# A change to a kernel

A Trainium2 kernel in Tile. Each change is traced through the code before it is run; then its result is given, and at the end why.

## The inputs

From the reference program:

~~~python
D_MODEL = 1024
BATCH = 1
SEQ = 128
DEPTH = 1
DEC_BATCH = 1
DEC_SEQ = 1024
PAST_LEN = 128
GRID_W = 64
HEAD_DIM = 64
ATTN_WIDTH = D_MODEL // 2
N_Q_HEADS = ATTN_WIDTH // HEAD_DIM
N_KV_HEADS = N_Q_HEADS // 4
KV_GROUP = N_Q_HEADS // N_KV_HEADS
AXIS_DIM = HEAD_DIM // 2
ROPE_THETA = 10000.0
ATTN_SCALE = HEAD_DIM ** -0.5
Q_BLOCK = 128
MLSTM_WIDTH = D_MODEL - ATTN_WIDTH
MLSTM_HEADS = 4
MLSTM_DK = MLSTM_WIDTH // MLSTM_HEADS
MLSTM_DV = MLSTM_DK
CHUNK = 128
D_FF = -(-8 * D_MODEL // (3 * 256)) * 256
EPS = 1e-6
F32 = jnp.float32
SPLIT_WIDTHS = [N_Q_HEADS * HEAD_DIM, N_KV_HEADS * HEAD_DIM, N_KV_HEADS * HEAD_DIM,
                MLSTM_WIDTH, MLSTM_WIDTH, MLSTM_WIDTH, MLSTM_WIDTH, 4 * MLSTM_HEADS]
N_IN = sum(SPLIT_WIDTHS)
SPLIT_POINTS = [int(v) for v in np.cumsum(SPLIT_WIDTHS)[:-1]]
kernel_name = 'hybrid_gqa_mlstm_diffusion_step'
_drawn_inputs = setup_inputs
def setup_inputs(seed: int = 0) -> dict:
    key = jax.random.key(seed)
    ks = jax.random.split(key, 24)
    nrm = lambda k, shape, s=1.0: jax.random.normal(k, shape, F32) * s
    base_gate = jnp.array([0.0, 1.0, 0.0, 1.0], F32)[:, None] * jnp.linspace(3.0, 6.0, MLSTM_HEADS, dtype=F32)[None, :]
    return {
        'x_prompt': nrm(ks[0], (BATCH, SEQ, D_MODEL)),
        'x_sample': nrm(ks[1], (DEC_BATCH, DEC_SEQ, D_MODEL)),
        'cache_k': nrm(ks[2], (DEC_BATCH, DEPTH, PAST_LEN, N_KV_HEADS, HEAD_DIM)),
        'cache_v': nrm(ks[3], (DEC_BATCH, DEPTH, PAST_LEN, N_KV_HEADS, HEAD_DIM)),
        'state_C': nrm(ks[4], (DEC_BATCH, DEPTH, 2, MLSTM_HEADS, MLSTM_DK, MLSTM_DV), 0.1),
        'state_n': nrm(ks[5], (DEC_BATCH, DEPTH, 2, MLSTM_HEADS, MLSTM_DK), 0.1),
        'state_m': nrm(ks[6], (DEC_BATCH, DEPTH, 2, MLSTM_HEADS), 0.5),
        'c': nrm(ks[7], (DEC_BATCH, D_MODEL)),
        'c_ctx': nrm(ks[8], (D_MODEL,)),
        'w_ada': nrm(ks[9], (DEPTH, D_MODEL, 6 * D_MODEL), 0.5 * D_MODEL ** -0.5),
        'b_ada': nrm(ks[10], (DEPTH, 6 * D_MODEL), 0.02),
        'norm1_w': 1.0 + nrm(ks[11], (DEPTH, D_MODEL), 0.05),
        'w_in': nrm(ks[12], (DEPTH, D_MODEL, N_IN), D_MODEL ** -0.5),
        'gate_bias': base_gate + nrm(ks[13], (DEPTH, 4, MLSTM_HEADS), 0.1),
        'q_norm_w': 1.0 + nrm(ks[14], (DEPTH, HEAD_DIM), 0.05),
        'k_norm_w': 1.0 + nrm(ks[15], (DEPTH, HEAD_DIM), 0.05),
        'mlstm_norm_w': 1.0 + nrm(ks[16], (DEPTH, MLSTM_WIDTH), 0.05),
        'w_out': nrm(ks[17], (DEPTH, D_MODEL, D_MODEL), D_MODEL ** -0.5),
        'norm2_w': 1.0 + nrm(ks[18], (DEPTH, D_MODEL), 0.05),
        'w_gu': nrm(ks[19], (DEPTH, D_MODEL, 2 * D_FF), D_MODEL ** -0.5),
        'w_down': nrm(ks[20], (DEPTH, D_FF, D_MODEL), D_FF ** -0.5),
        'final_norm_w': 1.0 + nrm(ks[21], (D_MODEL,), 0.05),
    }
def setup_inputs(seed=0):
    import zlib
    import numpy as np
    out = dict(_drawn_inputs(seed))
    spreads = {}
    factors = {'cache_k': 8.0,
     'cache_v': 8.0,
     'state_C': 8.0,
     'state_n': 8.0,
     'state_m': 8.0,
     'q_norm_w': 8.0,
     'mlstm_norm_w': 8.0,
     'norm2_w': 3.832}
    for name, (base, spread) in spreads.items():
        noise = np.random.default_rng([zlib.crc32(name.encode()), seed]).standard_normal(out[name].shape)
        drawn = base * np.exp(spread * noise) if base else spread * noise
        out[name] = __import__('jax').numpy.asarray(drawn.astype(out[name].dtype))
    for name, factor in factors.items():
        out[name] = (out[name] * factor).astype(out[name].dtype)
    return out
~~~

## The kernel

This version passes the check below. Parts that the changes do not touch are left out, as marked.

~~~python
import math
from contextlib import ExitStack, nullcontext
import concourse.bass as bass
import concourse.tile as tile
from concourse import mybir
from concourse._compat import with_exitstack
F32 = mybir.dt.float32
F32R = mybir.dt.float32r
F16 = mybir.dt.float16
BF16 = mybir.dt.bfloat16
I32 = mybir.dt.int32
AF = mybir.ActivationFunctionType
ALU = mybir.AluOpType
AX = mybir.AxisListType
PSUM = bass.MemoryType.PSUM
DRAM = bass.MemoryType.DRAM
P = 128
D = 1024
KD = D // P
# ... lines 20 to 23 left out
NKV = 2
HD = 64
NH = 4
N_IN = 2832
D_FF = 2816
NF = D_FF // P
EPS = 1e-6
CB = 3
# ... lines 32 to 38 stand in the diff
PAIRS = [(0, 1), (2, 3), (4,), (5, 6), (7, 8)]
NG = 3
CSB = 20
SINGLES = [(b,) for b in range(NB)]
DOWNWARD = [(0,)] + [(b,) for b in range(NB - 1, 0, -1)]
@with_exitstack
def hybrid_step(ctx: ExitStack, tc: tile.TileContext, I: dict, O: dict):
    nc = tc.nc
    mm = nc.tensor.matmul
# ... lines 48 to 50 left out
    dma = nc.sync.dma_start
# ... lines 52 to 54 left out
    def nm(s):
        uid[0] += 1
        return f"{s}_{uid[0]}"
    def weave(main, side, n_main, n_side):
        due = 0.0
        for units in main:
            due += n_side / n_main * (units or 1)
            while due >= 1.0:
                next(side, None)
                due -= 1.0
    def emit(gen):
        for _ in gen:
            pass
# ... lines 68 to 83 left out
    w_down = I["w_down"][0]
    cp = ctx.enter_context(tc.tile_pool(name="cp", bufs=1, reuse_waits="tile"))
    rowp = ctx.enter_context(tc.tile_pool(name="rowp", bufs=1, reuse_waits="tile"))
    wp = ctx.enter_context(tc.tile_pool(name="wpi", bufs=1, reuse_waits="tile"))
    drp = ctx.enter_context(tc.tile_pool(name="drp", bufs=1, space=DRAM, reuse_waits="tile"))
    es_b = ExitStack()
    psum = {"mm": es_b.enter_context(tc.tile_pool(name="pB", bufs=4, space=PSUM, reuse_waits="tile"))}
    turn_of = [0]
    def bank():
        turn_of[0] += 1
        at = psum["mm"] if "mm1" not in psum or turn_of[0] % 4 else psum["mm1"]
        return at.tile([P, 512], F32, name=nm("mm"), tag="mm")
    q_d = [drp.tile([P, 512], F32, name=f"q_d{b}") for b in range(NB)]
    hm_d = [drp.tile([P, NH, CT] if c else [CT, 512], F32, name=f"hm_d{c}") for c in range(NCH)]
    g_d = drp.tile([2, 2, D], F32, name="g_d")
    o_d = [drp.tile([P, 512], F32, name=f"o_d{i}") for i in range(2 * CB)]
    x1_d = [drp.tile([P, D], F32, name=f"x1_d{i}") for i in range(CB)]
# ... lines 101 to 104 left out
    def bc(ap, axis, shape):
        return ap.unsqueeze(axis).to_broadcast(shape)
    def rsqrt(tp, ss, n, inv, cap=16, plus=EPS):
        v = tp.tile([P, cap], F32, name=nm("rv"), tag="rv", bufs=2)[:, :n]
        y = tp.tile([P, cap], F32, name=nm("ry"), tag="ry", bufs=2)[:, :n]
        t = tp.tile([P, cap], F32, name=nm("rt"), tag="rt", bufs=2)[:, :n]
        h = tp.tile([P, cap], I32, name=nm("rh"), tag="rh", bufs=2)[:, :n]
        dve.tensor_scalar(out=v, in0=ss, scalar1=inv, scalar2=plus, op0=ALU.mult, op1=ALU.add)
        dve.tensor_scalar(out=h, in0=v.bitcast(I32), scalar1=1, scalar2=None, op0=ALU.logical_shift_right)
        dve.tensor_scalar(out=y.bitcast(I32), in0=h, scalar1=-1, scalar2=0x5F3759DF, op0=ALU.mult, op1=ALU.add)
        for _ in range(3):
# ... lines 116 to 119 left out
    def sub(out, full, hi, eng):
        (dve if eng == "dve" else pool).tensor_tensor(out=out, in0=full, in1=hi, op=ALU.subtract)
    loaded = {"n": 0}
    homes = {}
    raw_tags = ["iraw1"]
    piece_tags = ["wl", "ipair1", "ipair0", "wq", "iraw0"]
    def raw_tile():
        loaded["raw"] = (loaded.get("raw", -1) + 1) % (2 * len(raw_tags))
        return wp.tile([P, 1024], F32, name=nm("raw"), tag=raw_tags[loaded["raw"] // 2], bufs=2)
    def load_piece(srcs, shape, raw=None, own=None, tally=None):
        a, b = shape
        n = a * b
        def view(t):
            return t[:, :n].rearrange("p (a b) -> p a b", b=b)
        raw = raw_tile() if raw is None else raw
        if not own:
            loaded["n"] = (loaded["n"] + 1) % len(piece_tags)
            tag = piece_tags[loaded["n"]]
            at = homes.get(tag, wp)
            own = [at.tile([P, 1024], F32R, name=nm(t), tag=tag, bufs=2) for t in ("whi", "wlo")]
        hi, lo = own
        for part, ap_ in srcs:
            loaded["piece"] = dma(part(view(raw)), ap_).ins
# ... lines 143 to 150 stand in the diff
    def behind(key):
        return tc.issue_after(loaded[key]) if key in loaded else nullcontext()
    def powers(v, n):
        v = v[0:n]
        dve.tensor_scalar(out=v[:, 0:1], in0=v[:, 0:1], scalar1=2.0 ** -16, scalar2=None, op0=ALU.max)
# ... lines 156 to 166 stand in the diff
        mm(ps[:, 0:2], one, v[:, 2:4], start=True, stop=True)
        dve.tensor_copy(out, ps[:, 0:2])
        yield
    class Scaled:
        def __init__(self, srcs, shape, raws=None):
            self.srcs, self.shape, self.raws = srcs, shape, raws
        def ready(self):
            a, b = self.shape
            n = self.n = a * b
            raws = self.raws or [wp.tile([P, 1024], F32, name=nm("iraw"), tag=f"iraw{j // 2}", bufs=2) for j, _ in enumerate(self.srcs)]
            self.raws = raws
            for raw, src in zip(raws, self.srcs):
                for part, ap_ in src:
                    dma(part(raw[:, :n].rearrange("p (a b) -> p a b", b=b)), ap_)
            yield
            t = gp.tile([P, 20], F32, name=nm("isc"), tag="isc", bufs=3)
            for j, raw in enumerate(raws):
                for i in range(2):
                    with behind("evac"):
                        act(jkw[:, 0 : n // 2], raw[:, i * n // 2 : (i + 1) * n // 2], AF.Abs, accum_out=t[:, 12 + 2 * j + i : 13 + 2 * j + i])
                yield
            dve.tensor_reduce(out=t[:, 4:5], in_=t[:, 12:20], axis=AX.X, op=ALU.max)
            yield from power_scale(gp, one1, t[:, 4:5], t[:, 6:8])
            self.t, self.scale = t, t[:, 6:7]
# ... lines 191 to 196 left out
        def pairs(self, dve_every=2):
            out = []
            n, b = self.n, self.shape[1]
            for j, raw in enumerate(self.raws):
                w = wp.tile([P, 2, 1024], F16, name=nm("ipair"), tag=f"ipair{j // 2}", bufs=2)
                hi, lo = w[:, 0, :n], w[:, 1, :n]
                if j % dve_every == 0:
                    act(hi, raw[:, :n], AF.Copy, scale=self.scale)
                    dve.scalar_tensor_tensor(out=lo, in0=raw[:, :n], scalar=self.scale, in1=hi, op0=ALU.mult, op1=ALU.subtract)
                else:
                    act(raw[:, :n], raw[:, :n], AF.Copy, scale=self.scale)
                    nc.scalar.copy(hi, raw[:, :n])
                    sub(lo, raw[:, :n], hi, "dve")
                out.append(tuple(v.rearrange("p (a b) -> p a b", b=b) for v in (hi, lo)))
            return out
        def part(self, tiles, cs):
            b = self.shape[1]
            for j, (raw, w) in enumerate(zip(self.raws, tiles)):
                hi, lo, v = (t.rearrange("p (a b) -> p a b", b=b)[:, :, cs] for t in (w[:, 0], w[:, 1], raw))
                if j % 2 == 0 or cs.start == 0:
                    act(hi, v, AF.Copy, scale=self.scale)
                    dve.scalar_tensor_tensor(out=lo, in0=v, scalar=self.scale, in1=hi, op0=ALU.mult, op1=ALU.subtract)
                else:
                    act(v, v, AF.Copy, scale=self.scale)
                    nc.scalar.copy(hi, v)
                    sub(lo, v, hi, "dve")
# ... lines 223 to 254 left out
    p0 = es0.enter_context(tc.tile_pool(name="p0", bufs=1, reuse_waits="tile"))
# ... lines 256 to 265 left out
    x3 = [p0.tile([P, CB, D], F32, name=f"x3_{c}") for c in range(NCH)]
# ... lines 267 to 282 left out
    ps = bank()
# ... lines 284 to 286 left out
    ps = bank()
# ... lines 288 to 292 left out
    act(thc, cT, AF.Tanh, scale=0.5)
# ... lines 294 to 315 left out
    def strip_products(ps, k, silp, rows, turn=0):
# ... lines 317 to 319 left out
        ps = new()
# ... lines 321 to 323 left out
    def normalise(c):
        ssx = p0.tile([P, CB], F32, name=f"ssx{c}")
        for i in range(CB):
            jk = p0.tile([P, D], BF16, name=nm("jk"), tag="jk", bufs=2)
# ... lines 328 to 362 left out
    hT = [(hTp if c < 2 else rowp).tile([P, 2, KD, CT], F16, name=f"hT{c}", tag=f"hT{c}" if c < 2 else "b4") for c in range(NCH)]
# ... lines 364 to 381 left out
    def ada_rest(ns, silp, new_a4, new_part, new_row, early=2, whole=False, store=dma):
        def rows_of(n, j, q, half):
            a4 = new_a4()
            lo = n * D + j * 512 + q * 256
# ... lines 386 to 389 left out
        for u, (n, j, q, half) in enumerate(units):
# ... lines 391 to 408 left out
            lo = n * D + j * 512
# ... lines 410 to 431 left out
    def linear_tok(pieces, c0, n, evac, groups=PAIRS, new=bankA):
        for grp in groups:
            banks = [new() for _ in grp]
            for k in range(KD):
                wh, wl = pieces[k // 2]
                for ps, b in zip(banks, grp):
                    c, i = divmod(b, CB)
                    sl = slice(i * P, (i + 1) * P)
# ... lines 440 to 446 left out
    def evac_kvg(b, ps):
# ... lines 448 to 450 left out
        for t in range(2):
            g4, b4 = (v.rearrange("p (d t h) -> p d t h", d=2, t=2)[:, :, t] for v in (ps[:, 256:272], gbias))
            dve.scalar_tensor_tensor(out=Gv[:, :, t, 4 * b : 4 * b + 4], in0=g4, scalar=kvg.inv, in1=b4, op0=ALU.mult, op1=ALU.add)
    def features(c):
        v = x3[c].rearrange("p b (k x) -> p k b x", k=KD)
        hh, hl = (t[c].rearrange("p k (b x) -> p k b x", b=CB) for t in (hTh, hTl))
# ... lines 457 to 481 left out
    mlp = es1.enter_context(tc.tile_pool(name="mlp", bufs=1, reuse_waits="tile"))
    mwh = mlp.tile([P, 512], F32, name="mwh")
    for tag, shape, bufs, dt in (("hm", [P, NB, P], 2, F32), ("ssh", [P, NB], 2, F32), ("nu", [P, 2, P + 1], 4, F32), ("it", [P, 2, P + 1], 3, F32),
                                 ("dn", [P, 2], 3, F32), ("jkh", [P, P], 1, BF16), ("sd", [P, 2, P], 4, F32), ("dt", [P, 2, P], 4, F32),
                                 ("so", [P, P], 9, F32), ("va", [P, P + 1], 9, F32), ("kT", [P, P], 9, F32), ("th", [P, P], 1, F32),
                                 ("kt", [P, P], 2, F32), ("wv", [P, 2, P + 1], 2, F32), ("c0f", [P, P + 1], 2, F32), ("c0b", [P, P + 1], 2, F32),
                                 ("cs", [P, P + 1], CSB, F32), ("qTm", [P, NCH * CT], 2, F32)):
        mlp.tile(shape, dt, name=f"lay_{tag}", tag=tag, bufs=bufs)
    def gate_work(mlp):
        def g1(name, dt=F32, rows=P):
            return mlp.tile([P, P + 1], dt, name=name, tag="cs", bufs=CSB)[0:rows, 0:P]
        one = g1("one")
# ... lines 494 to 505 left out
        ps = bank()
# ... lines 507 to 514 left out
        act(ga, ga, AF.Exp, scale=-1.0)
        dve.tensor_scalar(out=gb_, in0=ga, scalar1=1.0, scalar2=None, op0=ALU.add)
        act(gc, gb_, AF.Ln)
        act(gd, gc, AF.Exp, scale=-1.0)
# ... lines 519 to 534 left out
        for _ in range(10):
            yield
        ps = bank()
        transpose(ps[0:1, 0:P], ends[:, 0:1])
        transpose(ps[0:1, P : 2 * P], ends[:, 1:2])
        be, ae = g1("be", rows=1), g1("ae", rows=1)
# ... lines 541 to 570 left out
        for _ in range(8):
            yield
        ps = bank()
# ... lines 574 to 597 left out
        for _ in range(6):
            yield
        ps = bank()
# ... lines 601 to 604 left out
    def norm_rope(qp, cc, ss, x, nb, nh, w, rb):
# ... lines 606 to 618 left out
        t2 = qp.tile([P, 1024], F32, name=nm("nr1"), tag="nr0", bufs=1)[:, 0 : n * HD].rearrange("p (b h d) -> p b h d", b=nb, d=HD)
# ... lines 620 to 642 left out
        for _ in range(3):
            yield
        ps = bank()
# ... lines 646 to 652 left out
        for _ in range(4):
            yield
        ps = bank()
# ... lines 656 to 659 left out
        held = {}
# ... lines 661 to 683 left out
    def head_project(h, st):
        along = 1 if h == NH - 1 else 0
        w = groups_in[h + 1]
        pieces = [tuple(v.rearrange("p (a b) -> p a b", b=4 * P) for v in (t[:, 0], t[:, 1])) for t in head_w]
# ... lines 688 to 741 left out
        def q_group(cs):
            banks = [bankA() for _ in cs]
            for k in range(KD):
                wh, wl = pieces[k // 2]
# ... lines 746 to 758 left out
        for i, _ in enumerate(linear_tok(pieces, P, 3 * P, evac, DOWNWARD if along else SINGLES)):
# ... lines 760 to 766 left out
    def head_mlstm(h, st):
# ... lines 768 to 770 left out
            dve.scalar_tensor_tensor(out=st["raw"][b], in0=states[d, b], scalar=decb[:, col : col + 1], in1=st["raw"][b],
                                     op0=ALU.mult, op1=ALU.add)
# ... lines 773 to 806 left out
        for b in range(NB):
# ... lines 808 to 810 left out
            _, va, so = blocks[b]
# ... lines 812 to 840 left out
            jk = mlp.tile([P, P], BF16, name=nm("jkh"), tag="jkh", bufs=1)
# ... lines 842 to 868 left out
    qp = es_r.enter_context(tc.tile_pool(name="qp", bufs=1, side="right", reuse_waits="tile"))
# ... lines 870 to 888 left out
    def key_stacks():
        for grp in ((0, 1, 2, 3), (4, 5, 6, 7), (8, 9)):
# ... lines 891 to 895 left out
            for kv in range(NKV):
# ... lines 897 to 899 left out
                hi = kst[kv][own, 0, cs]
# ... lines 901 to 937 left out
    ap2 = es_att.enter_context(tc.tile_pool(name="ap2", bufs=1, side="right", reuse_waits="tile"))
    es_ps = ExitStack()
    psum["S"] = es_ps.enter_context(tc.tile_pool(name="pS", bufs=1, space=PSUM, reuse_waits="tile"))
    es_d = ExitStack()
    for name, bufs in (("mm", 3), ("wi", 2)):
        psum[name] = (es_ps if name == "mm" else es_d).enter_context(tc.tile_pool(name="p" + name, bufs=bufs, space=PSUM, reuse_waits="tile"))
    def attention(c, oT, done, ha=200, hv=200, spill=None):
        late = []
        for i in range(CB):
            b = c * CB + i
            nk = 1 if b == 0 else NB
            with hot(ha):
# ... lines 950 to 952 left out
                flat = qr.rearrange("p h d -> p (h d)")
# ... lines 954 to 964 left out
            for h in range(NQ):
# ... lines 966 to 998 left out
                if h % 2 == 1:
                    def values(phT=phT, plT=plT, kv=kv, nk=nk, b=b, i=i, j=h // 2):
                        if j == 0:
                            oT.append(new_oT() if spill is None else ap2.tile([P, 4, P], F32, name=nm("oS"), tag="oS", bufs=1))
# ... lines 1003 to 1039 left out
            kept[n] = (xg, fp)[n].tile([P, 512], F32, name=nm("gl"), tag="gl", bufs=1)
            dma(kept[n], g_d[idx, 1:2, cs].to_broadcast([P, 512]))
        gl = kept[n]
        gx = xg.tile([P, 512], F32, name=nm("gx"), tag="gx", bufs=1)
        dma(gx, g_d[idx, 0:1, cs].to_broadcast([P, 512]))
        return lambda b: gx if b == 0 else gl
    nt2 = [3]
    def t2():
        return ft.tile([P, 512], F32, name=nm("t2"), tag="t2", bufs=nt2[0])
    def add_gated(x1, ps, g, n, eng=dve):
# ... lines 1050 to 1053 left out
    def three_blocks(lhs, pieces, nk, done):
        for grp in ((0,), (1, 2)):
            banks = [bank() for _ in grp]
            for k in range(nk):
                wh, wl = pieces[k // 2]
# ... lines 1059 to 1067 left out
    def out_pieces(half, n, raw=None):
        pieces = []
        for j in range(2):
            r0 = half * 512 + 2 * j * P
            rows = w_out[r0 : r0 + 2 * P, n * 512 : (n + 1) * 512].rearrange("(a p) n -> p a n", p=P)
# ... lines 1073 to 1077 left out
            gl = xg.tile([P, 512], F32, name=nm("gl"), tag=("gl", "gx")[n], bufs=1)
# ... lines 1079 to 1084 left out
            gl = xe.tile([P, 512], F32, name=nm("hmr"), tag="hmr", bufs=2)
# ... lines 1086 to 1088 left out
    def out_block(ws, n, th, tl):
        ps = bank()
        for k in range(4):
            wh = ws[n][k // 2][0]
# ... lines 1093 to 1098 left out
    def prefill(cur, nxt):
# ... lines 1100 to 1104 left out
            hm = xe.tile([P, 512], F32, name=nm("hmr"), tag="hmr", bufs=2)
# ... lines 1106 to 1116 left out
        ws = [ws_first]
# ... lines 1118 to 1122 left out
        gx = [gx_all[:, n * 512 : (n + 1) * 512] for n in range(2)]
# ... lines 1124 to 1182 left out
    def attn_out_first(oT, ready):
# ... lines 1184 to 1196 left out
        def out():
            for n in range(2):
                cs = slice(n * 512, (n + 1) * 512)
                ws = []
                for j in range(2):
                    rows = w_out[2 * j * P : (2 * j + 2) * P, cs].rearrange("(a p) n -> p a n", p=P)
# ... lines 1203 to 1207 left out
                for i in range(CB):
# ... lines 1209 to 1216 left out
                    ps = out_block([ws], 0, th, tl)
# ... lines 1218 to 1222 left out
        def ahead():
            rows = mlp.tile([P, NCH * CT], F32, name="hmra", tag="qTm", bufs=2)
            hms = [rows[:, b * 512 : (b + 1) * 512] for b in range(2)]
# ... lines 1226 to 1229 left out
    def attn_out(a, oT, row, home, spilled=None):
        gs = row_pair(row)
        x1, parts = a["x1"], []
        for i in range(CB):
            th, tl = home(i)
            parts.append((th, tl))
# ... lines 1236 to 1242 left out
        for n in range(2):
            with nullcontext() if spilled else tc.issue_after(loaded["turned"]):
                ws = out_pieces(0, n)
            for i, (th, tl) in enumerate(parts):
                ps = out_block([ws], 0, th, tl)
# ... lines 1248 to 1253 left out
    def stats(rows):
        s1 = fp.tile([P, CB], F32, name=nm("s1"), tag="s1", bufs=3)
        for i, x in enumerate(rows):
            jk = ft.tile([P, D], BF16, name=nm("jk"), tag="t2", bufs=nt2[0])
            act(jk, x, AF.Square, accum_out=s1[:, i : i + 1])
        r = rsqrt(fp, s1[:, 0 : len(rows)], len(rows), 1.0 / D, CB)
        return [r[:, i : i + 1] for i in range(len(rows))]
    def norm2(c, a, i):
        x1 = a["x1"][i]
        if "h2" not in a:
            a["h2"] = a_tiles()
        th, tl = a["h2"]
# ... lines 1266 to 1268 left out
        for half in range(2):
            with hot(800):
                y = t2()
                act(y, x1[:, half * 512 : (half + 1) * 512], AF.Copy, scale=r)
# ... lines 1273 to 1276 left out
                for j in range(4):
                    k = half * 4 + j
                    if j == 0 and c == 0:
                        act(full[:, j, :], ps[:, j * P : (j + 1) * P], AF.Identity, scale=scale2[:, k, cnd : cnd + 1], bias=shift2[:, k, cnd : cnd + 1])
# ... lines 1281 to 1289 left out
    def products(ps, wh, wl, th, tl):
        for k in range(KD):
            mm(ps, wh[:, k, :], th[:, k, :], start=(k == 0), stop=False)
            mm(ps, wh[:, k, :], tl[:, k, :], start=False, stop=False)
            mm(ps, wl[:, k, :], th[:, k, :], start=False, stop=(k == KD - 1))
    def gate_up(a, f0, nf):
        th, tl = a["h2"]
        acts = a["act"] = []
        for f in range(f0, f0 + nf):
            if True:
                pg, pu = bank(), bank()
                for off, ps in ((0, pg), (D_FF, pu)):
                    src = w_gu[f + (NF if off else 0)].rearrange("p (k n) -> p k n", k=KD)
                    wh, wl = load_piece([(full_view, src)], (KD, P), tally=2 * f + (off > 0))
                    products(ps[:, 0:CT], wh, wl, th, tl)
                    yield 6
                parts = [(slice(0, CT), pg[:, 0:CT], pu[:, 0:CT])]
            tn = fp.tile([P, CT], F32, name=nm("tn"), tag="tn", bufs=2)
            for cs, g, u in parts:
# ... lines 1309 to 1315 stand in the diff
            acts.append((ah, al))
    def down(c, a, f0, nf, n):
        g = gate_bc(1, n)
        acts = a["act"]
        pieces = []
# ... lines 1321 to 1330 stand in the diff
        for n in range(2):
            fw.append(xg.tile([P, 512], F32, name=nm("fw"), tag=("gl", "gx")[n], bufs=1))
            dma(fw[n], I["final_norm_w"][n * 512 : (n + 1) * 512].rearrange("(o n) -> o n", o=1).to_broadcast([P, 512]))
        rs = stats(x1)
        for i in range(CB):
            r = rs[i]
            for n in range(2):
                v = x1[i][:, n * 512 : (n + 1) * 512]
                dve.scalar_tensor_tensor(out=v, in0=v, scalar=r, in1=fw[n], op0=ALU.mult, op1=ALU.mult)
            dma(yrow(c * CB + i), x1[i])
            yield
# ... lines 1342 to 1359 stand in the diff
        F = a4p.tile([P, KD, P], F32, name=nm("F"), tag="A4", bufs=7)
        wide = psum["S"].tile([P, 3, 512], F32, name=nm("S"), tag="S") if i % 2 == 0 else None
        for half in range(2):
            with hot(600):
                y = t2()
                act(y, x1[:, half * 512 : (half + 1) * 512], AF.Copy, scale=r)
                ps = wide[:, half] if i % 2 == 0 else psum["po"].tile([P, 512], F32, name=nm("po"), tag="po")
                for j in range(4):
                    transpose(ps[:, j * P : (j + 1) * P], y[:, j * P : (j + 1) * P])
                for j in range(4):
                    k = half * 4 + j
                    s, t = mods6[:, k, 0:1], mods6[:, k, 1:2]
                    if j == 0:
                        act(F[:, k], ps[:, j * P : (j + 1) * P], AF.Identity, scale=s, bias=t)
# ... lines 1374 to 1376 left out
        for half, b in ((0, B11), (1, B21)) if c == 1 else ((1, B22),):
            v = F[:, half * 4 : half * 4 + 4]
            with hot(600):
                nc.scalar.copy(Bt[:, b, 0, :, at], v)
                sub(Bt[:, b, 1, :, at], v, Bt[:, b, 0, :, at], "dve")
            yield
        if c == 1:
            firsts.append(F)
# ... lines 1385 to 1387 left out
        with hot(600):
            dve.tensor_tensor(out=T[:, T1], in0=first[:, 0:4], in1=F[:, 0:4], op=ALU.subtract)
            dve.tensor_tensor(out=T[:, T2], in0=F[:, 4:8], in1=T[:, T1], op=ALU.add)
            dve.tensor_tensor(out=T[:, T3], in0=F[:, 0:4], in1=F[:, 4:8], op=ALU.subtract)
            dve.tensor_tensor(out=T[:, T4], in0=first[:, 4:8], in1=T[:, T2], op=ALU.subtract)
        yield
        for j in (0, 2):
            with hot(600):
                nc.scalar.copy(Bt[:, j : j + 2, 0, :, at], T[:, j : j + 2])
                sub(Bt[:, j : j + 2, 1, :, at], T[:, j : j + 2], Bt[:, j : j + 2, 0, :, at], "dve")
            yield
    def weights6(f):
        raws = []
        for off in (0, D_FF):
            raw = raw_tile()
            dma(raw.rearrange("p (k n) -> p k n", k=KD), w_gu[f + (NF if off else 0)].rearrange("p (k n) -> p k n", k=KD))
            raws.append(raw)
        g, u = (raw.rearrange("p (a n) -> p a n", a=2) for raw in raws)
# ... lines 1406 to 1411 left out
        for names, v in (((A11, A12), g), ((S2, S4), S[:, 2:4]), ((S3, S1), S[:, 0:2]), ((A22,), u[:, 1:2])):
            n = len(names)
            t = a4p.tile([P, 2, 2, 512], F16, name=nm("A"), tag="A4", bufs=7)
            act(t[:, 0:n, 0], v, AF.Copy, scale=six[:, 2:3])
            dve.scalar_tensor_tensor(out=t[:, 0:n, 1], in0=v, scalar=six[:, 2:3], in1=t[:, 0:n, 0], op0=ALU.mult, op1=ALU.subtract)
# ... lines 1417 to 1419 left out
    def pair6(f, Bt, acts):
        ops = weights6(f) if f > 0 else first_ops
        a, b, c, d = (bank()[:, 0:CT] for _ in range(4))
        def product(n, ps, first):
            (wh, wl), bt = ops[PRODUCTS[n][0]], Bt[:, PRODUCTS[n][1]]
            for k in range(4):
                mm(ps, wh[:, k], bt[:, 0, k], start=first and k == 0, stop=False, skip_group_check=True)
                mm(ps, wh[:, k], bt[:, 1, k], start=False, stop=False, skip_group_check=True)
                mm(ps, wl[:, k], bt[:, 0, k], start=False, stop=k == 3, skip_group_check=True)
        def u(tag, bufs=1):
            return up.tile([P, CT], F32, name=nm(tag), tag=tag, bufs=bufs)
        product(0, a, True)
        p1 = u("p1", 2)
        nc.scalar.copy(p1, a)
        yield
        product(1, b, True)
        u2 = u("u2", 2)
        dve.tensor_tensor(out=u2, in0=b, in1=p1, op=ALU.subtract)
# ... lines 1438 to 1441 left out
        u3 = u("u3")
        dve.tensor_tensor(out=u3, in0=c, in1=u2, op=ALU.add)
        c22 = u("c22")
        dve.tensor_tensor(out=c22, in0=u3, in1=d, op=ALU.subtract)
        yield
        product(4, a, False)
        tn = up.tile([P, 2, CT], F32, name=nm("tn"), tag="tn", bufs=2)
        act(tn[:, 0], a, AF.Tanh, scale=six[:, 5:6])
        yield
        product(5, d, False)
        gb = u("gb")
        dve.tensor_tensor(out=gb, in0=d, in1=u2, op=ALU.subtract)
        act(tn[:, 1], gb, AF.Tanh, scale=six[:, 5:6])
        dve.scalar_tensor_tensor(out=tn[:, 1], in0=tn[:, 1], scalar=1.0, in1=c22, op0=ALU.add, op1=ALU.mult)
        dve.tensor_tensor(out=tn[:, 1], in0=tn[:, 1], in1=gb, op=ALU.mult)
        yield
        product(6, c, False)
        c21 = u("c21")
        dve.tensor_tensor(out=c21, in0=c, in1=u2, op=ALU.add)
        dve.scalar_tensor_tensor(out=tn[:, 0], in0=tn[:, 0], scalar=1.0, in1=c21, op0=ALU.add, op1=ALU.mult)
# ... lines 1462 to 1493 stand in the diff
            for i in range(2 * CB):
                ps = bank()
                down_block6(ps, pieces, acts, i)
                add_gated(x1[i], ps, gs[n], n)
                yield
    def last_rsqrt(st):
        q = up.tile([P, 4], F32, name=nm("lq"), tag="lq", bufs=2)
        act(q[:, 0:1], st[:, 1:2], AF.Sqrt, scale=1.0 / D, bias=st[:, 2:3])
        dve.tensor_scalar(out=q[:, 1:2], in0=st[:, 1:2], scalar1=1.0 / D, scalar2=st[:, 2:3], op0=ALU.mult, op1=ALU.add)
# ... lines 1503 to 1508 left out
    def down_last(x1, acts, f0, nf, gs):
        fw = a4p.tile([P, D], F32, name="fw", tag="A4", bufs=7)
        dma(fw, I["final_norm_w"].rearrange("(o n) -> o n", o=1).to_broadcast([P, D]))
        ws = [down_pieces6(f0, nf, n) for n in range(2)]
        for i in range(2 * CB):
            st = up.tile([P, 4], F32, name=nm("st"), tag="st", bufs=4)
            for n in range(2):
                ps = bank()
                down_block6(ps, ws[n], acts, i)
                add_gated(x1[i], ps, gs[n], n)
                v = x1[i][:, n * 512 : (n + 1) * 512]
                jk = ft.tile([P, D], BF16, name=nm("jk"), tag="t2", bufs=nt2[0])
                act(jk[:, 0:512], v, AF.Square, accum_out=st[:, n : n + 1])
                if n == 0:
                    dve.tensor_scalar(out=st[:, 2:3], in0=st[:, 0:1], scalar1=1.0 / D, scalar2=EPS, op0=ALU.mult, op1=ALU.add)
                    dve.tensor_tensor(out=v, in0=v, in1=fw[:, 0:512], op=ALU.mult)
            r = last_rsqrt(st)
            lo, hi = x1[i][:, 0:512], x1[i][:, 512:1024]
            act(lo, lo, AF.Copy, scale=r)
            dve.scalar_tensor_tensor(out=hi, in0=hi, scalar=r, in1=fw[:, 512:1024], op0=ALU.mult, op1=ALU.mult)
            nc.scalar.dma_start(yrow(CB + i)[:, 0:512], lo)
            dma(yrow(CB + i)[:, 512:1024], hi)
# ... lines 1531 to 1537 left out
    for h in range(1, NH):
# ... lines 1539 to 1541 left out
        emit(scan)
    scan = sts[NH - 1]["scan"]
    ps = bank()
# ... lines 1545 to 1549 left out
    while len(done) < CB:
        next(att)
    weave(scan, beside((ada, 0.8), (first, 0.55)), 37, 37)
    emit(first)
    emit(ada)
    emit(scan)
    ws_first, hms_first = ahead()
    es1.close()
    es_d.close()
    for name, bufs in (("mm1", 1), ("po", 1)):
        psum[name] = es_ps.enter_context(tc.tile_pool(name="q" + name, bufs=bufs, space=PSUM, reuse_waits="tile"))
    homes["wq"] = ctx.enter_context(tc.tile_pool(name="wq", bufs=1, reuse_waits="tile"))
    xe = ctx.enter_context(tc.tile_pool(name="xe", bufs=1, reuse_waits="tile"))
    xg = ctx.enter_context(tc.tile_pool(name="xg", bufs=1, reuse_waits="tile"))
# ... lines 1564 to 1571 stand in the diff
    es_f = ExitStack()
    h0p = es_f.enter_context(tc.tile_pool(name="h0p", bufs=1, reuse_waits="tile"))
# ... lines 1574 to 1580 stand in the diff
    cur["x1"], nxt["x1"] = x1_first, new_x1(1)
    due = 0.0
    for _ in prefill(cur, nxt):
        due += 0.35
        while due >= 1.0:
            with tc.issue_after(cur["gate"]), tc.issue_after(loaded["gate"]), tc.issue_after(loaded["hm"]), tc.issue_after(loaded["pe"]):
                next(att, None)
            due -= 1.0
    hlp = es_f.enter_context(tc.tile_pool(name="hlp", bufs=1, reuse_waits="tile"))
    def groups(c, a, lst):
        for f0, nf in lst:
            yield from gate_up(a, f0, nf)
            yield from down(c, a, f0, nf, 0)
            yield from down(c, a, f0, nf, 1)
    far = {}
    def mixing(tp, tag, bufs):
        t = tp.tile([P, NQ, P], F32R, name=nm("mx"), tag=tag, bufs=bufs)
# ... lines 1598 to 1604 left out
    with tc.issue_after(loaded["gate"]):
        for _ in range(4):
            next(main)
    side = attention_side()
    weave(main, side, 18 * sum(nf for _, nf in GROUPS[:NG]) - 24, 39)
    emit(side)
# ... lines 1611 to 1615 left out
    Bt = btp.tile([P, 7, 2, 4, CT], F16, name="Bt")
# ... lines 1617 to 1619 left out
    def scaled_down():
        for i, units in enumerate(down(0, cur, *GROUPS[-1], 0)):
            if i == 3:
                weight_scale()
            yield units
    main = chain(groups(0, cur, GROUPS[NG:-1]), gate_up(cur, *GROUPS[-1]), scaled_down())
    weave(main, chain([None] * 6, feats), 18 * sum(nf for _, nf in GROUPS[NG:-1]) + 15 * GROUPS[-1][1], 48)
    emit(feats)
# ... lines 1628 to 1640 stand in the diff
    fp = ctx.enter_context(tc.tile_pool(name="fp6", bufs=1, reuse_waits="tile"))
    raw_tags.append(piece_tags.pop())
    x6 = nxt["x1"] + far["x1"]
    gs6 = row_pair(g_d[1, 1])
    done6 = finish(0, cur)
    for f0, nf in SIX:
        acts = []
        for f in range(f0, f0 + nf):
# ... lines 1649 to 1654 stand in the diff
            down_last(x6, acts, f0, nf, gs6)
    es_6.close()
TC_OPTS = dict(schedule_with_timeline_sim=True)
_INS = ["x_prompt", "x_sample", "cache_k", "cache_v", "state_C", "state_n", "state_m", "c", "c_ctx",
        "w_ada", "b_ada", "norm1_w", "w_in", "gate_bias", "q_norm_w", "k_norm_w", "mlstm_norm_w",
        "w_out", "norm2_w", "w_gu", "w_down", "final_norm_w"]
_OUTS = [("y_prompt", (1, 128, 1024)), ("y_sample", (1, 1024, 1024)), ("new_cache_k", (1, 1, 128, 2, 64)),
         ("new_cache_v", (1, 1, 128, 2, 64)), ("new_state_C", (1, 1, 2, 4, 128, 128)),
         ("new_state_n", (1, 1, 2, 4, 128)), ("new_state_m", (1, 1, 2, 4))]
def _constants():
# ... lines 1665 to 1673 left out
    for ids in (t // grid, t % grid):
        ang = ids.astype(f)[:, None] * inv
        cos.append(np.concatenate([np.cos(ang), np.cos(ang)], 1))
        sin.append(np.concatenate([-np.sin(ang), np.sin(ang)], 1))
# ... lines 1678 to 1681 left out
def kernel(**inputs):
# ... lines 1683 to 1692 left out
    host["w_gu"] = host["w_gu"].reshape(1, KD, P, 2 * NF, P).transpose(0, 3, 2, 1, 4).reshape(1, 2 * NF, P, D)
# ... lines 1694 to 1702 left out
    return tuple(r.results[0][f"out_{name}_dram"] for name, _ in _OUTS)
~~~

## The check

Each version is built for the chip and then run in the instruction-level simulator with its race detector on. The run must end, and the outputs must be finite and agree with the reference within bounds. A version can fail by a data race, a semaphore race, a deadlock, NaN or inf, wrong values, a read of memory that it has not written, or a refusal by the build. The simulator fills memory that was never written with NaN and refuses most reads of bytes that still belong to an earlier tile. Tile gives a tile its slot at its first write; tiles of one tag take their slots in the order in which the code first writes them, while other ready work may be reordered; a deadlock over slots is found when the kernel is built.

## Change 1, to the kernel above

~~~diff
--- before.py
+++ after.py
@@ -32,7 +32,8 @@
 NCH = NB // CB
 CT = CB * P
 GROUPS = [(0, 4), (4, 4), (8, 4), (12, 5), (17, 5)]
-SIX = [(0, 4), (4, 4), (8, 4), (12, 4), (16, 3), (19, 3)]
+SIX = [(0, 6), (6, 6), (12, 6), (18, 4)]
+DOWN_C = 2.0 ** -46
 T1, T2, T3, T4, B22, B11, B21 = range(7)
 A11, A12, S3, S1, S2, S4, A22 = range(7)
 PRODUCTS = ((A11, B11), (S2, T2), (S1, T1), (S3, T3), (A12, B21), (S4, B22), (A22, T4))
@@ -143,8 +144,8 @@
         nc.scalar.copy(hi[:, :n], raw[:, :n])
         sub(lo[:, :n], raw[:, :n], hi[:, :n].bitcast(F32), "dve")
         if tally is not None:
-            jk = ft.tile([P, D], BF16, name=nm("jk"), tag="t2", bufs=nt2[0])
-            act(jk[:, :n], hi[:, :n].bitcast(F32), AF.Abs, accum_out=wsum[:, tally : tally + 1])
+            jk = ft.tile([P, D], BF16, name=nm("jk"), tag="jk", bufs=1)
+            act(jk[:, :n], hi[:, :n].bitcast(F32), AF.Square if tally < 2 * NF else AF.Abs, accum_out=wsum[:, tally : tally + 1])
         return view(hi), view(lo)
     full_view = lambda v: v
     norms = []
@@ -156,11 +157,14 @@
         dve.tensor_scalar(out=v[:, 1:2].bitcast(I32), in0=v[:, 0:1].bitcast(I32), scalar1=0x7F800000, scalar2=None, op0=ALU.bitwise_and)
         dve.tensor_scalar(out=v[:, 2:3].bitcast(I32), in0=v[:, 1:2].bitcast(I32), scalar1=-1, scalar2=266 * 2 ** 23, op0=ALU.mult, op1=ALU.add)
         dve.tensor_scalar(out=v[:, 3:4], in0=v[:, 1:2], scalar1=2.0 ** -12, scalar2=None, op0=ALU.mult)
-    def power_scale(tp, one, bound, out):
+    def power_scale(tp, one, bound, out, squares=False):
         ps = bank()
         transpose(ps[0:1, 0:P], bound)
         v = tp.tile([1, 4], F32, name=nm("pv"), tag="pv", bufs=2)
         dve.tensor_reduce(out=v[:, 0:1], in_=ps[0:1, 0:P], axis=AX.X, op=ALU.max)
+        if squares:
+            dve.tensor_scalar(out=v[:, 1:2].bitcast(I32), in0=v[:, 0:1].bitcast(I32), scalar1=1, scalar2=None, op0=ALU.logical_shift_right)
+            dve.tensor_scalar(out=v[:, 0:1].bitcast(I32), in0=v[:, 1:2].bitcast(I32), scalar1=1, scalar2=0x1FC00000, op0=ALU.mult, op1=ALU.add)
         powers(v, 1)
         yield
         ps = bank()
@@ -1309,7 +1313,7 @@
                 act(tn[:, cs], g, AF.Tanh, scale=0.5)
                 dve.scalar_tensor_tensor(out=tn[:, cs], in0=tn[:, cs], scalar=1.0, in1=u, op0=ALU.add, op1=ALU.mult)
                 dve.tensor_tensor(out=tn[:, cs], in0=tn[:, cs], in1=g, op=ALU.mult)
-            hl = hlp.tile([P, 2, CT], F32R, name=nm("hl"), tag="hl", bufs=5)
+            hl = hlp.tile([P, 2, CT], F32R, name=nm("hl"), tag="hl", bufs=4)
             ah, al = hl[:, 0], hl[:, 1]
             nc.scalar.copy(ah, tn)
             sub(al, tn, ah.bitcast(F32), "pool")
@@ -1321,10 +1325,12 @@
         for j in range(0, nf, 2):
             m = min(2, nf - j)
             rows = w_down[(f0 + j) * P : (f0 + j + m) * P, n * 512 : (n + 1) * 512].rearrange("(a p) n -> p a n", p=P)
-            pieces.append(load_piece([(full_view, rows)], (m, 512)))
+            pieces.append(load_piece([(full_view, rows)], (m, 512), tally=2 * NF + tallied[0]))
+            tallied[0] += 1
         yield from three_blocks(
             lambda k, i: (acts[k][0][:, i * P : (i + 1) * P], acts[k][1][:, i * P : (i + 1) * P]),
             pieces, nf, lambda i, ps: add_gated(a["x1"][i], ps, g(c * CB + i), n))
+    tallied = [0]
     def finish(c, a):
         x1 = a["x1"]
         fw = []
@@ -1342,18 +1348,23 @@
     def six_scales():
         dve.tensor_reduce(out=six[:, 6:7], in_=shift2[:, :, 1], axis=AX.X, op=ALU.max, apply_absolute_value=True)
         dve.tensor_reduce(out=six[:, 7:8], in_=scale2[:, :, 1], axis=AX.X, op=ALU.max, apply_absolute_value=True)
-        dve.scalar_tensor_tensor(out=six[:, 7:8], in0=six[:, 7:8], scalar=float(D) ** 0.5, in1=six[:, 6:7], op0=ALU.mult, op1=ALU.add)
+        dve.tensor_scalar(out=six[:, 7:8], in0=six[:, 7:8], scalar1=six[:, 6:7], scalar2=float(D) ** 0.5, op0=ALU.add, op1=ALU.mult)
         yield
         yield from power_scale(fp, ones, six[:, 7:8], six[:, 0:2])
         for t, src in ((0, scale2), (1, shift2)):
             dve.tensor_scalar(out=mods6[:, :, t], in0=src[:, :, 1], scalar1=six[:, 0:1], scalar2=None, op0=ALU.mult)
         yield
     def weight_scale():
-        dve.tensor_reduce(out=six[:, 7:8], in_=wsum, axis=AX.X, op=ALU.max)
-        emit(power_scale(fp, ones, six[:, 7:8], six[:, 2:4]))
+        dve.tensor_reduce(out=six[:, 7:8], in_=wsum[:, 0 : 2 * NF], axis=AX.X, op=ALU.max)
+        emit(power_scale(fp, ones, six[:, 7:8], six[:, 2:4], squares=True))
         dve.tensor_tensor(out=six[:, 4:5], in0=six[:, 1:2], in1=six[:, 3:4], op=ALU.mult)
         dve.tensor_tensor(out=six[:, 6:7], in0=six[:, 4:5], in1=six[:, 4:5], op=ALU.mult)
         dve.tensor_scalar(out=six[:, 5:6], in0=six[:, 4:5], scalar1=0.5, scalar2=None, op0=ALU.mult)
+    def down_scale():
+        n = tallied[0]
+        dve.tensor_reduce(out=six[:, 7:8], in_=wsum[:, 2 * NF : 2 * NF + n], axis=AX.X, op=ALU.max)
+        emit(power_scale(fp, ones, six[:, 7:8], six[:, 8:10]))
+        dve.scalar_tensor_tensor(out=six[:, 10:11], in0=six[:, 6:7], scalar=1.0 / DOWN_C, in1=six[:, 9:10], op0=ALU.mult, op1=ALU.mult)
     def features6(a, c, i, Bt, firsts):
         x1, r = a["x1"][i], a["rs"][i]
         at = slice(i * P, (i + 1) * P)
@@ -1462,32 +1473,47 @@
         dve.tensor_tensor(out=tn[:, 0], in0=tn[:, 0], in1=a, op=ALU.mult)
         hl = new_hl(f)
         flat = tn.rearrange("p a n -> p (a n)")
-        act(hl[:, 0], flat, AF.Copy, scale=six[:, 6:7])
-        dve.scalar_tensor_tensor(out=hl[:, 1], in0=flat, scalar=six[:, 6:7], in1=hl[:, 0].bitcast(F32), op0=ALU.mult, op1=ALU.subtract)
+        act(hl[:, 0], flat, AF.Copy, scale=DOWN_C)
+        h2 = up.tile([P, 2 * CT], F32, name=nm("h2"), tag="h2", bufs=1)
+        act(h2, hl[:, 0], AF.Copy, scale=2.0 ** 11)
+        dve.scalar_tensor_tensor(out=hl[:, 1], in0=flat, scalar=DOWN_C * 2.0 ** 11, in1=h2, op0=ALU.mult, op1=ALU.subtract)
         acts.append(hl)
         yield
     late_hl = {}
     def new_hl(f):
-        if f % 6 < 4:
-            return up.tile([P, 2, 2 * CT], F32R, name=nm("hl"), tag="hl", bufs=4)
+        if f % 11 < 7:
+            return up.tile([P, 2, 2 * CT], F16, name=nm("hl"), tag="hl", bufs=7)
         if "t" not in late_hl:
-            late_hl["t"] = rowp.tile([P, 2, 2, 2 * CT], F32R, name="hl_late", tag="b4")
-        return late_hl["t"][:, f % 6 - 4]
+            late_hl["t"] = rowp.tile([P, 4, 2, 2 * CT], F16, name="hl_late", tag="b4")
+        return late_hl["t"][:, f % 11 - 7]
     def down_pieces6(f0, nf, n):
         pieces = []
         for j in range(0, nf, 2):
             m = min(2, nf - j)
             rows = w_down[(f0 + j) * P : (f0 + j + m) * P, n * 512 : (n + 1) * 512].rearrange("(a p) n -> p a n", p=P)
-            pieces.append(load_piece([(full_view, rows)], (m, 512)))
+            pieces.append(half_piece(rows, m))
         return pieces
+    def half_piece(rows, m):
+        raw = raw_tile()
+        n = m * 512
+        loaded["n"] = (loaded["n"] + 1) % len(piece_tags)
+        tag = piece_tags[loaded["n"]]
+        at = homes.get(tag, wp)
+        hi, lo = [at.tile([P, 2, 1024], F16, name=nm(t), tag=tag, bufs=2) for t in ("whi", "wlo")]
+        dma(raw[:, :n].rearrange("p (a b) -> p a b", b=512), rows)
+        act(hi[:, 0, :n], raw[:, :n], AF.Copy, scale=six[:, 8:9])
+        dve.scalar_tensor_tensor(out=lo[:, 0, :n], in0=raw[:, :n], scalar=six[:, 8:9], in1=hi[:, 0, :n], op0=ALU.mult, op1=ALU.subtract)
+        act(hi[:, 1, :n], hi[:, 0, :n], AF.Copy, scale=2.0 ** -11)
+        return hi, lo
     def down_block6(ps, pieces, acts, i):
         nf = len(acts)
         sl = slice(i * P, (i + 1) * P)
         for k, hl in enumerate(acts):
             wh, wl = pieces[k // 2]
-            mm(ps, hl[:, 0, sl], wh[:, k % 2, :], start=(k == 0), stop=False)
-            mm(ps, hl[:, 0, sl], wl[:, k % 2, :], start=False, stop=False)
-            mm(ps, hl[:, 1, sl], wh[:, k % 2, :], start=False, stop=(k == nf - 1))
+            ws = slice(k % 2 * 512, k % 2 * 512 + 512)
+            mm(ps, hl[:, 0, sl], wh[:, 0, ws], start=(k == 0), stop=False)
+            mm(ps, hl[:, 0, sl], wl[:, 0, ws], start=False, stop=False)
+            mm(ps, hl[:, 1, sl], wh[:, 1, ws], start=False, stop=(k == nf - 1))
     def down6(x1, acts, f0, nf, gs):
         for n in range(2):
             pieces = down_pieces6(f0, nf, n)
@@ -1564,8 +1590,8 @@
     homes["wl"] = ctx.enter_context(tc.tile_pool(name="wl", bufs=1, reuse_waits="tile"))
     x1p = ctx.enter_context(tc.tile_pool(name="x1p", bufs=1, reuse_waits="tile"))
     sx = ctx.enter_context(tc.tile_pool(name="sx", bufs=1, reuse_waits="tile"))
-    six = sx.tile([P, 8], F32, name="six")
-    wsum = sx.tile([P, 2 * NF], F32, name="wsum")
+    six = sx.tile([P, 12], F32, name="six")
+    wsum = sx.tile([P, 4 * NF], F32, name="wsum")
     mods6 = sx.tile([P, KD, 2], F32, name="mods6")
     ones = sx.tile([1, P], F32, name="ones")
     dve.memset(ones, 1.0)
@@ -1574,7 +1600,7 @@
     for tag in ("b2", "b3"):
         h0p.tile([P, KD, CT], F32R, name=f"lay_{tag}", tag=tag)
     ft = es_f.enter_context(tc.tile_pool(name="ft", bufs=1, reuse_waits="tile"))
-    for tag, bufs in (("t2", 3),):
+    for tag, bufs in (("t2", 3), ("jk", 1)):
         ft.tile([P, 512], F32, name=f"lay_{tag}", tag=tag, bufs=bufs)
     fp = es_f.enter_context(tc.tile_pool(name="fp", bufs=1, reuse_waits="tile"))
     cur, nxt = {}, {}
@@ -1628,13 +1654,14 @@
     main = down(0, cur, *GROUPS[-1], 1)
     next(main)
     first_ops = weights6(0)
+    down_scale()
     emit(main)
     es_f.close()
     es_ps.close()
     del psum["mm1"], psum["po"]
     psum["mm"] = ctx.enter_context(tc.tile_pool(name="p8", bufs=8, space=PSUM, reuse_waits="tile"))
     up = ctx.enter_context(tc.tile_pool(name="up", bufs=1, reuse_waits="tile"))
-    for tag, n, bufs in (("p1", CT, 2), ("u2", CT, 2), ("u3", CT, 1), ("c22", CT, 1), ("c21", CT, 1), ("gb", CT, 1), ("tn", 2 * CT, 2), ("hl", 4 * CT, 4)):
+    for tag, n, bufs in (("p1", CT, 2), ("u2", CT, 2), ("u3", CT, 1), ("c22", CT, 1), ("c21", CT, 1), ("gb", CT, 1), ("tn", 2 * CT, 2), ("hl", 2 * CT, 7), ("h2", 2 * CT, 1)):
         up.tile([P, n], F32, name=f"lay_{tag}", tag=tag, bufs=bufs)
     nt2[0] = 4
     ft = ctx.enter_context(tc.tile_pool(name="ft6", bufs=1, reuse_waits="tile"))
@@ -1649,6 +1676,9 @@
             for _ in pair6(f, Bt, acts):
                 if f > 0:
                     next(done6, None)
+            if f == 1:
+                for g in gs6:
+                    act(g, g, AF.Copy, scale=six[:, 10:11])
         if (f0, nf) != SIX[-1]:
             emit(down6(x6, acts, f0, nf, gs6))
         else:
~~~

### Trace

1. Hunks in order.
   - `SIX` becomes 6,6,6,4, and `DOWN_C` is new.
   - The `load_piece` tally moves its junk to tag "jk" and uses Square below column 44, Abs above.
   - `power_scale` gains `squares`.
   - `gate_up` takes "hl" with bufs 4 instead of 5.
   - `down` tallies into columns 44 and up, counted by `tallied`.
   - `six_scales` and `weight_scale` change their bounds, and `down_scale` is new.
   - `pair6` writes F16 `hl` through a new "h2" tile.
   - `new_hl` rotates modulo 11.
   - `half_piece` builds F16 weight pairs, and `down_block6` reads them.
   - `six` grows to 12 columns and `wsum` to 88.
   - `ft` lays out "jk".
   - `down_scale()` is called after `weights6(0)`.
   - The `up` layout changes.
   - `gs6` is scaled after f == 1.

2. `SIX` and `new_hl`. Are late slots reused too early? f0..5 take up-slots 0..5. f6 takes up-slot 6, f7..10 take late 0..3, and f11 (11 % 11 = 0) takes up-slot 0, whose reader is the first group's `down6`, traced earlier. f12..17 take up-slots 1..6, last read by groups 0 and 1. f18..21 take late 0..3, whose group-1 readers come earlier. At most six are live at once, so no cycle arises here.

3. Sizes there. Late tile: 4*2*768*2 = 12288 B, equal to the old 2*2*768*4. Tag "hl" in `up`: 7 * 3072 = 21504 B, plus h2 at 3072 B, gives 24576 B, exactly the old 4 * 6144. A [P,2,1024] F16 piece is 4096 B, the same as [P,1024] F32R.

4. Tally columns. Groups of 4,4,4,5,5 give 2+2+2+3+3 = 12 pieces per n, hence 24. Columns 44..67 lie inside 88. At `down_scale()`, `next(main)` has run the whole piece loop of the last `down`, since the pieces are loaded before `three_blocks` first yields. All columns read are therefore written. `tallied = [0]` is bound before any call of `down` runs.

5. `squares`. The sum of squares per partition of w_gu (deviation 1/32, 1024 values) is near 1.1. Shifting its bits right by one and adding 0x1FC00000 gives about 1.07. The fp32 ALU rounds the integer near 2^30 to a multiple of about 64, harmless because `powers` keeps only the exponent. The scale is about 2^12, and each scaled norm stays below 2^13. A Strassen sum of four terms is at most 32768, under the F16 limit.

6. `DOWN_C`. Could F16 overflow? The scaled feature norm is at most 2^13 and a scaled weight column norm at most 2^13 * sqrt(128), so g and u stay below 2^29.5. (tanh+1)*g*u stays below 2^60, and times 2^-46 that is 2^14. Underflow is the other side: typical values near 2^-10 leave `hl[:, 1]`, lifted by 2^11, with an absolute error of about 2^-36 in the original unit. That is negligible.

7. The products. `hl[:,1]` carries 2^11 times the remainder and `wh[:, 1]` carries 2^-11, so the third matmul matches. All operands are F16. The final factor `six[:, 10:11]` = six[6] * 2^46 * six[9] undoes DOWN_C, the feature and weight scales and the down scale. `down_scale` overwrites only columns 7..10, so column 6 still holds the value from `weight_scale`. `gs6` is scaled once, before the first `down6` at f == 5. The body of `row_pair` is left out.

8. `tensor_scalar` with a [P,1] fp32 scalar1 and an immediate scalar2 is legal, as the Trainium skill's scalar operand rules for the Vector engine allow either kind.

9. Space in the es_f phase. `ft` gains 2048 B for "jk", `sx` gains (4+44)*4 = 192 B, and `hlp` loses one slot of 2*384*4 = 3072 B. The net is 832 B less, so no refusal for space follows.

10. The slot removed in `gate_up`: `hl = hlp.tile([P, 2, CT], F32R, ..., tag="hl", bufs=4)`. How many are live at once? `GROUPS = [(0, 4), (4, 4), (8, 4), (12, 5), (17, 5)]` is an unchanged context line. `groups` runs `gate_up(a, f0, nf)` fully, then `down` for n=0 and n=1, each reading every `acts[k]`.
    - Group (0,4): four tiles in slots 0..3, all read by both downs, then freed.
    - Group (4,4) and group (8,4): the same.
    - Group (12,5): f=12..15 fill the four slots. f=16 needs a fifth tile, first written by `nc.scalar.copy(ah, tn)`. It must wait until the tile of f=12 is released.

11. Can reordering release the f=12 tile first? Its readers are the k=0 matmuls of three token blocks for n=0 and three for n=1, six accumulation groups. Each `done` that empties a bank comes only after k=4, which reads the fifth tile. Early starts would need six open banks. `bank()` draws from "mm" with 3 bufs and "mm1" with 1, four in all. At most four of the six groups can start, so the f=12 tile keeps unread readers. The fifth tile waits on the release, the release waits on a bank, and the banks wait on k=4 with the fifth tile. The cycle is closed.

12. Could another line give a fifth slot? `hlp` is a pool of its own, and only `gate_up` takes "hl" from it. The late tile in `rowp` serves `new_hl` alone. `weave` changes only where side work is interleaved. Nothing opens the cycle, and group (17,5) has the same need.

13. Weighing. The arithmetic of the F16 down path and its slots holds up. The one fault is four "hl" slots against five simultaneously live tiles, present on every schedule and met when slots are assigned during the build, before any value is computed. The forecast is a slot deadlock at f=16 of the group (12, 5).

Verdict before the run: it deadlocks (chance of passing: 4 in 100).

### Result

The version deadlocked.

~~~text
DeadlockException: Deadlock detected!
Tile fw_2283_11554 (needed by I-11555, InstDMACopy from kernel.py::1339) is waiting for a slot of tag 'gl' of pool 'xg' (bufs=1); all of that tag's slots are held by gl_1600_8051.
Tile hmr_2256_11399 (needed by I-11400, InstDMACopy from kernel.py::1090) is waiting for a slot of tag 'hmr' of pool 'xe' (bufs=2); all of that tag's slots are held by hmr_2071_10422, hmr_2072_10424.
Tile gx_2090_10522 (needed by I-10523, InstDMACopy from kernel.py::1048) is waiting for a slot of tag 'gx' of pool 'xg' (bufs=1); all of that tag's slots are held by gx_2054_10361.
Tile hl_2053_10358 (needed by I-10359, InstTensorCopy from kernel.py::1318) is waiting for a slot of tag 'hl' of pool 'hlp' (bufs=4); all of that tag's slots are held by hl_1992_9989, hl_2004_10062, hl_2020_10161, hl_2037_10259.
Tile mm_2084_10466 (needed by I-10467, InstMatmult from kernel.py::1097) is waiting for a slot of tag 'mm' of pool 'qmm1' (bufs=1); all of that tag's slots are held by mm_2067_10387.
Tile mm_2086_10494 (needed by I-10495, InstMatmult from kernel.py::1097) is waiting for a slot of tag 'mm' of pool 'pmm' (bufs=3); all of that tag's slots are held by mm_2069_10408, mm_2070_10409, mm_2082_10450.
Tile whi_2100_10541 (needed by I-10544, InstTensorCopy from kernel.py::144) is waiting for a slot of tag 'ipair0' of pool 'wpi' (bufs=2); all of that tag's slots are held by whi_2064_10380, wlo_2065_10381.
Tile raw_2107_10561 (needed by I-10564, InstDMACopy from kernel.py::143) is waiting for a slot of tag 'iraw1' of pool 'wpi' (bufs=2); all of that tag's slots are held by raw_2099_10540, raw_2104_10555.
Tile whi_2105_10556 (needed by I-10559, InstTensorCopy from kernel.py::144) is waiting for a slot of tag 'wq' of pool 'wq' (bufs=2); all of that tag's slots are held by whi_2077_10439, wlo_2078_10440.
If the tiles on a line above must be live at the same time, raise bufs= for their tag or give some of them another tag.
[cut]
~~~

## Trying a fix

Steps 10 and 11 found this fault: `hl_2053`, the f=16 tile of group (12, 5), waits on the four `hlp` slots held by `hl_1992` to `hl_2037`. No group may exceed four; splitting `GROUPS` supplies that without the 3072 B that the change saved.

~~~diff
--- before.py
+++ after.py
@@ -32,5 +32,5 @@
 NCH = NB // CB
 CT = CB * P
-GROUPS = [(0, 4), (4, 4), (8, 4), (12, 5), (17, 5)]
+GROUPS = [(0, 4), (4, 4), (8, 4), (12, 4), (16, 3), (19, 3)]
 SIX = [(0, 6), (6, 6), (12, 6), (18, 4)]
 DOWN_C = 2.0 ** -46
~~~

Every group now needs at most four "hl" tiles, so its `down` calls can finish and free them. No space is added, and the pieces still number 2+2+2+2+2+2 = 12 per half, so 24 tally columns. The risk is `scaled_down`: `i == 3` must still occur with three tiles, which is likely. A hidden numeric fault in the F16 path remains possible. Chance of passing: 83 in 100.

The patched version passed the check.

The run confirms that groups of at most four fit the four "hl" slots and that `weight_scale` works with a last group of three; the patched version was not run on a chip. The patch cures the fault and keeps the whole change. It gives up the two groups of five, so `add_gated` runs over one more group. Raising `bufs` to 5 is another place, at 3072 B whose fit no run printed here tested. That `scaled_down` reaches `i == 3` was guessed from left-out lines.

## Why change 1 failed

Tiles that must be live together need as many slots of their tag, as the message itself advises. `gate_up` writes a whole group's tiles before `down` reads them, so the largest entry of `GROUPS` sets the count. Before the change `bufs=5` matched that entry. The build stops while ordering instructions, so the failing version gives no program that a chip could run.

The trace in hindsight. Steps 10 and 11 decided it, and step 9 counted the space rightly.

Step 5 has one slip. "near 1.1" followed by "gives about 1.07": the halved bits turn 1.1 into 1.05. The exponent, and so the scale 2^12, is unaffected.

Step 6 has another slip. For a value near 2^-10 the F16 remainder is at most about 2^-21, and lifted by 2^11 it is at most about 2^-10, where F16 rounds by up to 2^-22. Undoing the lift gives an error of up to about 2^-33 in the unit after `DOWN_C`; 2^-36 holds only where the lifted remainder is below 2^-13. The error is still negligible beside 2^-10.

Step 11 rests partly on left-out lines of `three_blocks`, step 7 on `row_pair`. The F16 arithmetic of steps 5 to 7 was not reached in the failing version; the patched version ran it, and its outputs stayed within the bounds.

To carry over. When a change lowers `bufs` for a tag or enlarges a group of its tiles, count the tiles of that tag that must be written before the last reader of the oldest one can finish, using the largest group in the schedule list rather than the first.
